# A change to a kernel

A Trainium2 kernel in raw Bass. Each change is traced through the code before it is run; then its result is given, and at the end why.

## The inputs

From the reference program:

~~~python
D_MODEL = 1024
BATCH = 1
SEQ = 1024
DEPTH = 1
HEAD_DIM = 64
A_HEADS = 8
B_HEADS = 8
IDX_HEADS = 8
IDX_DIM = 64
DILATED_PATTERNS = ((128, 1), (512, 4), (2048, 16))
TOPK_MAX = 256
D_A = A_HEADS * HEAD_DIM
D_B = B_HEADS * HEAD_DIM
D_FF = ((8 * D_MODEL + 767) // 768) * 256
ROPE_THETA = 10000.0
RMS_EPS = 1e-6
BLOCK = 128
ATTN_SCALE = HEAD_DIM ** -0.5
IDX_SCALE = (IDX_DIM ** -0.5) * (IDX_HEADS ** -0.5)
IN_SPLITS = (D_A, D_A, D_A, D_B, HEAD_DIM, HEAD_DIM, IDX_HEADS * IDX_DIM, IDX_DIM, IDX_HEADS, D_MODEL, D_MODEL)
IN_OFFSETS = tuple(int(o) for o in np.cumsum(IN_SPLITS)[:-1])
D_IN = int(sum(IN_SPLITS))
MLA_HEADS = 4
MLA_NOPE = 128
MLA_ROPE = 64
MLA_V = 128
Q_LORA = D_MODEL // 4
KV_LORA = D_MODEL // 8
MLA_QK = MLA_NOPE + MLA_ROPE
MLA_WIDTH = MLA_HEADS * MLA_V
DIFF_HEADS = 4
DIFF_D = 64
DIFF_V = 2 * DIFF_D
DIFF_QK_WIDTH = DIFF_HEADS * 2 * DIFF_D
DIFF_WIDTH = DIFF_HEADS * DIFF_V
MIX_WIDTH = MLA_WIDTH + DIFF_WIDTH
D_FF_2 = 4 * D_MODEL
def setup_inputs(seed=0):
    out = dict(first_inputs(seed))
    for name, value in second_inputs(seed + 1).items():
        if name != "x":
            out[name + "_2"] = value
    return out
def setup_inputs(seed=0):
    import zlib
    import numpy as np
    out = dict(_drawn_inputs(seed))
    spreads = {}
    factors = {'norm_mix': 4.861,
     'norm_ffn': 2.951,
     'attn_norm_w_2': 2.816,
     'q_a_norm_w_2': 8.0,
     'kv_a_norm_w_2': 8.0,
     'mla_q_norm_w_2': 8.0,
     'mla_k_norm_w_2': 8.0,
     'diff_q_norm_w_2': 5.674,
     'diff_k_norm_w_2': 6.226,
     'diff_out_norm_w_2': 41.178,
     'mlp_norm_w_2': 9.195}
    for name, (base, spread) in spreads.items():
        noise = np.random.default_rng([zlib.crc32(name.encode()), seed]).standard_normal(out[name].shape)
        drawn = base * np.exp(spread * noise) if base else spread * noise
        out[name] = __import__('jax').numpy.asarray(drawn.astype(out[name].dtype))
    for name, factor in factors.items():
        out[name] = (out[name] * factor).astype(out[name].dtype)
    return out
~~~

## The kernel

This version passes the check below. Parts that the changes do not touch are left out, as marked.

~~~python
from contextlib import ExitStack
import math
import numpy as np
import concourse.bass as bass
from concourse import mybir
F32 = mybir.dt.float32
F32R = mybir.dt.float32r
I32 = mybir.dt.int32
ACT = mybir.ActivationFunctionType
ALU = mybir.AluOpType
AX = mybir.AxisListType
P = 128
T = 1024
D = 1024
QT = T // P
DC = D // P
HALF = 512
CH = P * DC
HD = 64
# ... lines 20 to 23 left out
ATTN_SCALE = HD ** -0.5
# ... lines 25 to 59 left out
    def mark(self, *key, by=1):
        self.count += by
        self.known[key] = self.count
        return self.sem, by
    def at(self, *key):
        return self.sem, self.known.get(key, 1) if self.known is not None else 1
# ... lines 66 to 75 left out
def _emit(nc, ctx, known, a):
    base0 = (nc.sbuf_base + 63) // 64 * 64
    def at(name, offset, shape, dt=F32):
        return nc.alloc_sbuf_tensor_at(name, shape, dt, offset=base0 + offset)
    K = 1024
    G1, G2, WB, M0, X0, R0 = 0, 64 * K, 128 * K, 152 * K, 152 * K + 7424, 184 * K + 7424
    g1h, g1l = at("g1_hi", G1, [P, DC, T], F32R), at("g1_lo", G1 + 32 * K, [P, DC, T], F32R)
    g2h, g2l = at("g2_hi", G2, [P, DC, T], F32R), at("g2_lo", G2 + 32 * K, [P, DC, T], F32R)
    w_raw = [at(f"w_raw{s}", WB + 4 * K * s, [P, CH]) for s in range(2)]
    w_hi = [at(f"w_hi{s}", WB + 8 * K + 4 * K * s, [P, CH], F32R) for s in range(2)]
# ... lines 86 to 92 stand in the diff
    eps_c = at("eps_c", M0 + 6400, [P, 1])
    lam_v = at("lam_v", M0 + 6464, [HD, 8])
    lam_e = at("lam_e", M0 + 6528, [P, 4])
    mn, mnp = at("mn", M0 + 6592, [P, 8]), at("mn_part", M0 + 6624, [P, 8])
    sm = at("sm", M0 + 6656, [P, 8])
    rc = at("rc", M0 + 6720, [P, 8])
    wiT = at("wiT", M0 + 6848, [P, QT, 8])
    tab = at("tab", M0 + 7104, [HD, 4])
    edge, above = at("edge", M0 + 7168, [P, QT]), at("above", M0 + 7200, [P, QT])
    flip, spare = at("flip", M0 + 7232, [P, QT], I32), at("spare", M0 + 7264, [P, QT])
    xres = at("x_res", X0, [P, DC, T])
    ya = at("y_a", X0, [P, 4, T])
    yb = at("y_b", X0 + 16 * K, [P, 4, T])
    cosr, sinr = at("cos_r", R0, [P, T]), at("sin_r", R0 + 4 * K, [P, T])
    rot1, rot2 = at("rot1", R0 + 8 * K, [P, T]), at("rot2", R0 + 12 * K, [P, T])
    qab = [at(f"qa{s}", G2 + 4 * K * s, [P, T]) for s in range(2)]
    kab = [at(f"ka{s}", G2 + 8 * K + 4 * K * s, [P, T]) for s in range(2)]
# ... lines 110 to 132 left out
    tabf, tabh = at("tab_full", M0 + 7296, [HD, 8]), at("tab_hi", M0 + 7328, [HD, 8], F32R)
# ... lines 134 to 154 left out
    mpt = [at(f"mpt{s}", G1 + o * K, [P, HALF]) for s, o in enumerate((12, 14, 44))]
    cqf = [at(f"cqf{s}", X0 + o * K, [P, T]) for s, o in enumerate((12, 20, 24))]
    sqc = [at(f"sq_c{s}", o, [P, T]) for s, o in enumerate((X0 + 16 * K, R0, G2))]
    clh = [at(f"cl_hi{s}", o * K, [P, T], F32R) for s, o in enumerate((32, 92, 100))]
    cll = [at(f"cl_lo{s}", o * K, [P, T], F32R) for s, o in enumerate((40, 96, 104))]
    rkv = at("r_kv", G1 + 48 * K, [P, T])
    cos2, sin2, turned = at("cos_2", G2 + 44 * K, [P, T]), at("sin_2", G2 + 48 * K, [P, T]), at("cos_part", G2 + 60 * K, [P, T])
    swapped = [at(f"sin_part{s}", G2 + o * K, [P, T]) for s, o in enumerate((24, 8))]
    krz, uqz = at("kr_z", G2 + 52 * K, [P, T]), [at(f"uq_z{p}", G2 + (16 + 4 * p) * K, [P, T]) for p in range(2)]
    krb = at("kr_b", X0 + 28 * K, [P, T])
    mqr = [at(f"mqr{p}", X0 + o * K, [P, T]) for p, o in enumerate((20, 24))]
    def by_head(name, first, later, dt=F32):
        bufs = [at(f"{name}_{n}", o, [P, T], dt) for n, o in enumerate((first, later))]
        return [bufs[h > 0] for h in range(4)]
    sqn, mrt = by_head("sqn", G2 + 44 * K, G1 + 52 * K), by_head("mrt", G2 + 48 * K, G1 + 8 * K)
# ... lines 170 to 175 stand in the diff
        return [bufs[n] for n in (0, 1, 0, 2)]
    HI_Q, LO_Q, HI_K, LO_K = (64, 16, 100), (68, 20, 92), (72, 24, 104), (76, 28, 96)
# ... lines 178 to 180 left out
    rq, rk, rkl, rkz = ([at(f"{name}{s}", G2 + (28 * s + o) * K, [P, T], dt) for s in range(2)] for name, o, dt in (
        ("q_rope_hl", 16, F32R), ("k_rope_hh", 20, F32R), ("k_rope_lo", 24, F32R), ("k_rope", 24, F32)))
    mvb = [at(f"mv{s}", G2 + 56 * K + 4 * K * s, [P, QT, P]) for s in range(2)]
# ... lines 184 to 186 left out
    B_AT = {B11: G2, T1: G2 + 8 * K, B21: G2 + 16 * K, T2: G2 + 24 * K, B22: G1, T4: G1 + 8 * K, T3: G1 + 16 * K}
# ... lines 188 to 190 left out
    crow = [at(f"c{r}", G1 + (24 + 4 * r) * K, [P, T]) for r in range(2)]
# ... lines 192 to 210 left out
    def sig(name):
        return Signal(ctx.enter_context(nc.semaphore(name)), known.setdefault(name, {}))
    w_in_dma = [sig(f"w_loaded{s}") for s in range(2)]
    s_whi, s_wlo = sig("w_hi_done"), sig("w_lo_done")
    s_big = sig("big_done")
    s_rel = sig("big_released")
    s_arel = sig("big_read_act")
# ... lines 218 to 246 left out
    s_gt, s_sg = sig("gate_scaled"), sig("gate_done")
    s_mg, s_mgh, s_mgl = sig("merged"), sig("merged_hi"), sig("merged_lo")
# ... lines 249 to 254 stand in the diff
    s_ur = [[sig(f"up_weights_loaded{s}{t}") for t in range(2)] for s in range(2)]
    s_as, s_ah, s_al = sig("weight_sum"), sig("weight_block_hi"), sig("weight_block_lo")
# ... lines 257 to 343 left out
        stage = "lin" if name == "va0" else "rope"
# ... lines 345 to 405 left out
    def attend(units, filler, late, before=None):
# ... lines 407 to 468 left out
    filler, late = {}, {}
# ... lines 470 to 475 left out
    late[3], late[5] = [("lamp",)], [("lam",)]
# ... lines 477 to 485 left out
    for tiles, after in zip(batches[1:], ranks[1:]):
# ... lines 487 to 514 left out
    add("ss", "final")
    add("ss", "attn2")
# ... lines 517 to 526 left out
    add("dv0")
    add("dnorm", "dk", 0)
    add("v_t", "dv0")
# ... lines 530 to 535 stand in the diff
            27: [("uqr",)],
            28: [("mh", 0), ("mn0", "k", 0)],
            29: [("ksum", 0), ("v_t", "mv0"), ("mn0", "q", 0)],
# ... lines 539 to 542 left out
    carry = attend_pairs([(s, ti) for h in range(4) for s in d_steps[h] for ti in range(2)], filler, early, late)
# ... lines 544 to 549 left out
    early, late = {}, {}
    late[2] = [("dsq", "do", 2)]
    early[4] = [("donorm", 2)]
    late[4] = [("dsq", "do", 3)]
    early[6] = [("donorm", 3)]
    for h in range(3):
        u = 8 * h
        late[u] = [("mh", h + 1)]
        late[u + 1] = [("v_t", f"mv{h + 1}"), ("mn0", "q", h + 1)]
        early[u + 3] = [("mn1", "q", h + 1), ("mn2", "q", h + 1)]
# ... lines 560 to 565 stand in the diff
    carry = attend_pairs([(s, ti) for h in range(4) for s in m_steps[h] for ti in range(2)], {}, early, late)
    last_product(carry)
    add("y2split", 3)
    for j in range(DC):
        add("out2", j)
    add("ss", "mlp2")
# ... lines 572 to 577 left out
    for n in reversed([n for n, x in enumerate(S) if x[0] == "donorm" or (x[0] == "dnorm" and x[2])]):
        S.insert(apply_at(n, *S[n]), ("apply", *S[n]))
    def chunk_of(stage, x):
        if stage in ("rope", "lin"):
            return x[0]
        if stage in ("kiwi", "kbvb", "uqr"):
# ... lines 584 to 588 left out
        if stage in ("up", "mh", "out"):
# ... lines 590 to 595 left out
        elif stage in ("mlp1", "mlp2"):
# ... lines 597 to 688 left out
    def nb_of(key):
        return nb["f"] if key == "attn2" else nb["x" if key == "mix" else "r"]
# ... lines 691 to 697 left out
    def out_norm(h):
        return (sqy, rty) if h < 2 else (sqo, rto)
    def ss_of(key):
        return nb_of(key)["ss"]
# ... lines 702 to 728 left out
    def _(pe):
# ... lines 730 to 760 left out
        def passes(out, m, slot, terms, first=0, last=None):
            total = 3 * len(terms)
            for p in range(first, total if last is None else last):
                col, hi, lo, ready = terms[p // 3]
                if ready is not None and p % 3 == 0:
                    pe.wait_ge(*ready)
# ... lines 767 to 771 left out
        def weight_job(name, key, m, terms, by=s_rel, end=True):
# ... lines 773 to 783 left out
        def chunk_terms(xh, xl, n=DC, k0=0, ready=None, col=0):
            return [(col + P * k, xh[:, k0 + k, :], xl[:, k0 + k, :], ready(k) if ready else None) for k in range(n)]
        def full_product(key, by, terms, ready=None):
            out = take(key, by)
            for n, (w, x) in enumerate(terms):
                if ready is not None and n == len(terms) - 1:
                    pe.wait_ge(*ready)
                for h in range(2):
                    ins = pe.matmul(out[:, HALF * h:HALF * h + HALF], w, x[:, HALF * h:HALF * h + HALF],
                                    start=n == 0, stop=n == len(terms) - 1)
# ... lines 794 to 800 stand in the diff
            for b in range(QT // per_bank):
                if tn[0] >= 2:
                    pe.wait_ge(s_te.sem, tn[0] - 1)
# ... lines 804 to 810 left out
        pe.wait_ge(*s_mm.at("ones"))
# ... lines 812 to 817 left out
        for stage, *x in S:
            if stage == "biasrow":
                pe.wait_ge(*s_dv.at("onehot"))
                pe.wait_ge(*s_mm.at("tabr"))
                for q in range(2):
                    out = take(("br", q), s_arel)
                    for b in range(2):
                        ins = pe.matmul(out[0:8, HALF * b:HALF * b + HALF], tabr[:, :],
                                        ohr[:, T * q + HALF * b:T * q + HALF * b + HALF], start=True, stop=True)
                    ins.then_inc(*s_big.mark("br", q))
# ... lines 828 to 834 stand in the diff
                if j >= 3:
                    pe.wait_ge(*s_nl.at("mix", j - 3))
                if j % 3 == 2:
# ... lines 838 to 841 left out
            elif stage == "ss":
# ... lines 843 to 845 left out
                        sum_of_squares(key)
                    continue
                if key in ("q_a", "kv_a"):
# ... lines 849 to 858 stand in the diff
                gh, gl = (g1h, g1l) if norm == "mix" else (g2h, g2l)
                first = name in ("qi0", "dv0")
                weight_job(name, (name,), P, chunk_terms(gh, gl, ready=(lambda k: s_nl.at(norm, k)) if first else None),
                           by=s_arel if stage == "rope" else s_rel)
            elif stage == "ahead":
                weave(x[0])
            elif stage == "begin":
                name = weights_at(stage, x)
                gh, gl = (g2h, g2l) if x[0] == "krope" or (x[0] == "lin" and name[0] in "dc") else (g1h, g1l)
                job.update(name=name, key=(name,), m=P, terms=chunk_terms(gh, gl), done=0, bank=None,
                           by=s_rel if gh is g2h or name[:2] == "va" else s_arel)
            elif stage in ("kiwi", "kbvb"):
                weight_job(stage, (stage,), HD + 8 if stage == "kiwi" else P, chunk_terms(g1h, g1l), by=s_arel)
# ... lines 872 to 877 left out
            elif stage == "v_t":
                name, = x
                src = vf if name[0] == "v" else (dvf if name[0] == "d" else mvf[int(name[2])])
                ready = s_rel.at("mh", int(name[2]), "v") if name[0] == "m" else s_rel.at(name)
                if name == "dv0":
                    ready = s_hn.at("dv0")
# ... lines 884 to 1008 left out
            elif stage in BLOCKED:
# ... lines 1010 to 1032 left out
                for q in range(7):
                    pe.wait_ge(*s_blo.at(out_stage, q))
                    if q == 4:
                        pe.wait_ge(*s_arel.at("ss", key))
# ... lines 1037 to 1051 left out
                for gi, (f0, fn) in enumerate(groups1 if one else groups2):
# ... lines 1053 to 1056 left out
                    if gi == 3 and not one:
                        s_big.count = b1
                        for j in range(DC):
                            pe.wait_ge(s_wlo.sem, w1 + j + 1)
                            pe.wait_ge(*(s_rel.at(stage, j - 2) if j >= 2 else s_rel.at(stage, "part", gi - 1, DC - 2 + j)))
                            ready = (lambda k: s_xlo.at(stage, f0 + k)) if j == 0 else None
                            passes(big[(p0 + j) % 2], P, (w1 + j) % 2, chunk_terms(gh, gl, fn, ready=ready)).then_inc(*s_big.mark(stage, j))
# ... lines 1064 to 1068 left out
                    with pe.Fori(0, DC // 2, 1) as i:
                        for u in range(2):
# ... lines 1071 to 1074 left out
                            ready = (lambda k: s_xlo.at(stage, f0 + k)) if u == 0 else (lambda k: None)
                            passes(big[(p0 + u) % 2], P, (w1 + u) % 2, chunk_terms(gh, gl, fn, ready=ready)).then_inc(s_big.sem, 1)
# ... lines 1077 to 1087 left out
            elif stage in ("mlp1", "mlp2"):
# ... lines 1089 to 1094 left out
                for gi, (f0, fn) in enumerate(groups):
# ... lines 1096 to 1112 left out
                    with pe.Fori(0, n_down // 2, 1) as i:
                        for u in range(2):
                            pe.wait_ge(s_wlo.sem, i * 2 + (w1 + u + 1))
                            pe.wait_ge(s_rel.sem, i * 2 + (r1 + u - 1))
                            ready = (lambda k: (s_mgl.sem, a1 + k + 1) if k >= fn - 2 else None) if u == 0 else (lambda k: None)
                            passes(big[(p0 + u) % 2], P, (w1 + u) % 2, chunk_terms(g1h, g1l, fn, ready=ready)).then_inc(s_big.sem, 1)
# ... lines 1119 to 1128 left out
            elif stage == "dnorm":
                which, h = x
                pe.wait_ge(*s_msq.at(which, h))
                sq, _ = head_norm(which, h)
                full_product(("dnorm", which, h), s_arel, [(blocks[:, :], sq[:, :])])
# ... lines 1134 to 1140 stand in the diff
                    weight_job("uqr", ("uqr", pr), P, terms(pr), end=pr == 1)
            elif stage == "mh":
                h, = x
                q = [(P * k, clh[k][:, :], cll[k][:, :], None) for k in range(2)]
                kv = lambda n: [(P * (2 + n), clh[2][:, :], cll[2][:, :], s_nl.at("c", 2))]
                weight_job(f"mh{h}", ("mh", h, "q"), P, q, end=False)
                weight_job(f"mh{h}", ("mh", h, "k"), P, kv(0), end=False)
# ... lines 1148 to 1155 stand in the diff
        pt_log = []
        def split(w):
# ... lines 1158 to 1163 left out
            act.activation(w_hi[w % 2][:, 0:n], w_raw[w % 2][:, 0:n], ACT.Copy).then_inc(*s_whi.mark(w))
        def norm(key, j, xj, ready, gain, dest, free=(), scale=1.0):
            act.wait_ge(*ready)
# ... lines 1167 to 1169 left out
            n = nb_of(key)
            last = key in ("ffn", "mlp2") and j == DC - 1
            for part in ("square", "hi") if last else ("hi", "square"):
                if part == "hi" and dest is not None:
                    act.activation(dest, xj, ACT.Copy, scale=gains[:, g:g + 1]).then_inc(*s_nh.mark(key, j))
                if part == "square":
                    if j >= 2:
                        act.wait_ge(*(s_ssd if key == "attn2" else s_ss).at(key, j - 2))
                    act.activation(n["sq"][j % 2][:, :], xj, ACT.Square, scale=scale).then_inc(*s_sq.mark(key, j))
        def weight_hi(stage, q, n):
# ... lines 1180 to 1187 left out
            act.activation(ah[q][:, :], az[q][:, :] if src is None else src, ACT.Copy).then_inc(*s_ah.mark(stage, q, n))
        def read_bank(key, dest, width, free=()):
# ... lines 1190 to 1195 left out
            act.activation(dest, src, ACT.Copy).then_inc(*s_te.mark(*key))
            tn[0] += 1
        def root(key, mean, dest, free=(), final=None):
# ... lines 1199 to 1205 left out
            act.activation(dest, big[pair[key]][:, :], ACT.Ln, scale=mean, bias=eps_c[:, :]).then_inc(*s_arel.mark(*key))
            act.wait_ge(*s_arel.at(*key))
# ... lines 1208 to 1211 left out
        def take_out(key, rows):
# ... lines 1213 to 1218 left out
            act.activation(zb[0:rows, :], big[pair[key]][0:rows, :], ACT.Copy).then_inc(*s_arel.mark(*key))
            swap_log.append(key)
        exps, scales = [], []
        def scale_next():
# ... lines 1223 to 1225 left out
            for lane, i, m in lanes(st, 0):
                p, c = st["prob"][0][n % 2][:, lane, 0:keys(st, i)], 4 * (n % 2) + 2 * lane
                act.activation(p, p, ACT.Copy, scale=rc[:, c:c + 1]).then_inc(*s_nrm.mark(s, lane))
        def exp_next():
            if exps:
                key, ready, p, c = exps.pop(0)
                act.wait_ge(*s_rel.at(*ready))
                act.activation(p, p, ACT.Exp, scale=-1.0, bias=mn[:, c:c + 1], accum_out=sm[:, c:c + 1]).then_inc(*s_ex.mark(*key))
        act.wait_ge(*s_mm.at("ones"))
        for stage, *x in S:
# ... lines 1236 to 1247 left out
            if stage == "gate":
# ... lines 1249 to 1255 left out
                act.activation(gst(j)[:, :], big[pair[(name,)]][:, :], ACT.Copy).then_inc(*s_arel.mark(name))
            if stage == "iparts":
# ... lines 1258 to 1261 left out
                for m in range(2):
                    r = slice(HD * m, HD * m + HD)
                    act.activation(qst[c % 2][m][r, :], qab[c % 2][r, :], ACT.Copy).then_inc(*s_ih.mark(c, m))
            elif stage == "kparts":
                act.wait_ge(*s_dup.at("kiwi"))
                act.activation(kih[:, :], kib[:, :], ACT.Copy).then_inc(*s_ih.mark("k"))
            elif stage == "biasrow":
                for q in range(2):
                    act.wait_ge(*s_big.at("br", q))
                    act.activation(brow[:, T * q:T * q + T], big[pair[("br", q)]][0:8, :], ACT.Copy).then_inc(*s_arel.mark("br", q))
            elif stage == "lam":
                act.wait_ge(*s_big.at("lam"))
                act.activation(lam_e[:, 0:2], big[pair[("lam",)]][:, 0:2], ACT.Exp).then_inc(*s_arel.mark("lam"))
# ... lines 1275 to 1281 left out
            elif stage == "ss" and x[0] == "attn2":
                t, u = nb["r"]["sq"]
                act.wait_ge(*s_rel.at("ss", "attn2"))
                act.activation(u[:, :], t[:, :], ACT.Ln, scale=1 / D, bias=eps_c[:, :]).then_inc(*s_arel.mark("ln", "attn2"))
                act.wait_ge(*s_arel.at("ln", "attn2"))
                act.activation(u[:, :], u[:, :], ACT.Exp, scale=-0.5).then_inc(*s_r.mark("ss", "attn2"))
# ... lines 1288 to 1303 left out
            elif stage == "idx":
                c, = x
                for hh in range(2):
                    for i in range(2, QT):
# ... lines 1308 to 1312 left out
                        act.activation(rel[rn[0] % 2][:, 0:n], big[pair[key]][:, 0:n], ACT.Relu).then_inc(*s_arel.mark(*key))
# ... lines 1314 to 1357 left out
            elif stage in blocked_outs:
# ... lines 1359 to 1378 left out
                else:
# ... lines 1380 to 1395 left out
                    act.activation(bh[T2][:, jj, :], bz[T2][:, jj, :], ACT.Copy).then_inc(*s_bh.mark(stage, T2, jj))
                    if j == DC - 1:
                        weight_hi(mlp, S4, 0)
            elif stage in BLOCKED:
# ... lines 1400 to 1407 left out
                def read(m, q, dest, scale=1.0):
                    act.wait_ge(s_st.sem, st0 + 7 * m + q + 1)
                    act.activation(dest, tbank[q][:, :], ACT.Copy, scale=scale).then_inc(*s_ar.mark(stage, m, q))
                def act_hi(gi, k):
# ... lines 1412 to 1414 left out
                    act.activation(gh[:, k, :], gl[:, k, :].bitcast(F32), ACT.Copy).then_inc(*s_mgh.mark(stage, f))
                for m in range(NJ):
# ... lines 1417 to 1422 left out
                    else:
                        act.wait_ge(*s_r.at("ss", "ffn" if one else "mlp2"))
                    read(m, 0, crow[1][:, 0:HALF])
                    read(m, 1, crow[1][:, HALF:T], -1.0)
                    if m == 0:
                        act.wait_ge(*s_bf.at(out_stage, T4))
                        act.activation(bh[T4][:, :, :], bz[T4][:, :, :], ACT.Copy).then_inc(*s_bh.mark(out_stage, T4))
# ... lines 1430 to 1432 left out
                        act.activation(bh[T3][:, :, :], bz[T3][:, :, :], ACT.Copy).then_inc(*s_bh.mark(out_stage, T3))
# ... lines 1434 to 1478 left out
            elif stage in ("mlp1", "mlp2"):
# ... lines 1480 to 1482 left out
                for gi, (f0, fn) in enumerate(groups1 if one else groups2):
# ... lines 1484 to 1492 left out
                    with act.Fori(0, n_up // 2, 1) as i:
                        for u in range(2):
# ... lines 1495 to 1497 left out
                            act.activation(w_hi[sl][:, :], w_raw[sl][:, :], ACT.Copy).then_inc(s_whi.sem, 1)
# ... lines 1499 to 1501 left out
                            elif one:
                                act.wait_ge(s_rel.sem, i * 2 + (r0 + 2))
                                act.activation(g1h[:, i, :], tact[:, :], ACT.Copy).then_inc(s_mgh.sem, 1)
                            else:
                                act.wait_ge(s_dv.sem, i * 2 + (v0 + u + 1))
                                act.activation(g1h[:, i * 2 + u, :], tact[:, :], ACT.Copy).then_inc(s_mgh.sem, 1)
# ... lines 1508 to 1517 left out
                    else:
                        l1 = [w_in_dma[s].base("before", w1) for s in range(2)]
                        s_whi.count += DC
                        with act.Fori(0, DC // 2, 1) as i:
                            for u in range(2):
# ... lines 1523 to 1525 left out
                                act.activation(w_hi[sl][:, :], w_raw[sl][:, :], ACT.Copy).then_inc(s_whi.sem, 1)
            elif stage == "dsq" and x[0] != "do":
                which, h = x
                z = (dqb if which == "dq" else dkb)[h % 2]
                sq, _ = head_norm(which, h)
# ... lines 1531 to 1533 left out
                elif h >= 2:
                    act.wait_ge(*s_big.at("donorm", h - 2))
                act.activation(sq[:, :], z[:, :], ACT.Square).then_inc(*s_msq.mark(which, h))
            elif stage == "dsq":
                _, h = x
                act.wait_ge(*s_oe.at(d_steps[h][-1]))
                if h == 3:
                    act.wait_ge(*s_big.at("donorm", 2))
                elif h < 2:
                    act.wait_ge(*s_big.at("dnorm", "dk", h + 1))
                act.activation(out_norm(h)[0][:, :], yd[:, h, :], ACT.Square).then_inc(*s_msq.mark("do", h))
# ... lines 1545 to 1554 left out
            elif stage == "mn0":
# ... lines 1556 to 1558 left out
                sqz, mrz = norm_bufs(which, h)
                if n == 1:
                    act.wait_ge(*s_big.at("ss", "q_a"))
                elif n:
                    act.wait_ge(*s_big.at("mn", *mnorms[n - 1]))
# ... lines 1564 to 1567 left out
                        act.wait_ge(*s_hn.at("mk", h - 1))
                    act.activation(mrt[h][r, :], mqr[h // 2][r, :], ACT.Square)
                else:
# ... lines 1571 to 1576 stand in the diff
                if which == "q":
                    r = slice(HD * (h % 2), HD * (h % 2) + HD)
                    ins = act.activation(rq[h % 2][r, :], qrt[h][r, :], ACT.Copy)
                else:
                    ins = act.activation(rk[h % 2][:, :], rkz[h % 2][:, :], ACT.Copy)
                ins.then_inc(*s_mhi.mark(which, "rope", h))
                act.wait_ge(*s_hn.at(f"m{which}", h))
                hi, z = (qnh, qz) if which == "q" else (knh, kz)
                act.activation(hi[h][:, :], z[h][:, :], ACT.Copy).then_inc(*s_mhi.mark(which, h))
            elif stage == "mn2":
                which, h = x
                n = mnorms.index((which, h))
                root(("mn", which, h), 1 / MLA_QK, norm_bufs(which, h)[1][:, :],
                     [s_hn.at(*(("m" + mnorms[n - 1][0], mnorms[n - 1][1])))] if n > 1 else [])
            if stage == "cnorm":
# ... lines 1592 to 1595 left out
                act.activation(clh[n][:, :], cqf[n][:, :], ACT.Copy, scale=gains[:, g:g + 1]).then_inc(*s_nh.mark("c", n))
                if n == 1:
                    act.wait_ge(*s_rel.at(*final_score(d_steps[2][-1])))
                act.activation(sqc[n][:, :], cqf[n][:, :], ACT.Square).then_inc(*s_sq.mark("c", n))
    @block.vector
    def _(dve):
# ... lines 1602 to 1606 left out
        def rope(key, z, rows, ready):
# ... lines 1608 to 1615 left out
            dve.wait_ge(*ready)
            dve.tensor_tensor(rot1[0:rows, :], z[0:rows, :], cosr[0:rows, :], ALU.mult).then_inc(*s_cos.mark(*key))
        def norm_lo(key, j, xj, gain, hi, lo):
            g = GAINS[gain][0] + j
            dve.wait_ge(*s_nh.at(key, j))
            dve.scalar_tensor_tensor(out=lo, in0=xj, scalar=gains[:, g:g + 1], in1=hi.bitcast(F32), op0=ALU.mult,
                                     op1=ALU.subtract).then_inc(*s_nl.mark(key, j))
        def block_operands(stage, key, j):
            jj = j % 4
            gain = lambda at_j: gains[:, GAINS[key][0] + at_j:GAINS[key][0] + at_j + 1]
            def half_lo(q, at_j, part):
                dve.wait_ge(*s_bh.at(stage, q, at_j % 4))
                dve.scalar_tensor_tensor(out=bl[q][:, at_j % 4, :], in0=xres[:, at_j, part], scalar=gain(at_j),
                                         in1=bh[q][:, at_j % 4, :].bitcast(F32), op0=ALU.mult,
                                         op1=ALU.subtract).then_inc(*s_blo.mark(stage, q))
            if j < 4:
                dve.tensor_tensor(bz[T1][:, jj, :], xres[:, j, 0:HALF], xres[:, j, HALF:T],
                                  ALU.subtract).then_inc(*s_bf.mark(stage, T1, jj))
                half_lo(B11, j, slice(0, HALF))
            else:
# ... lines 1636 to 1640 left out
                dve.tensor_tensor(bl[T1][:, jj, :], bz[T1][:, jj, :], bh[T1][:, jj, :].bitcast(F32),
                                  ALU.subtract).then_inc(*s_blo.mark(stage, T1))
                half_lo(B21, j, slice(0, HALF))
            if j == DC - 1:
                for n in range(4):
                    half_lo(B22, 4 + n, slice(HALF, T))
                for q, at_j in ((T4, 4), (T3, 0)):
                    for n in range(4):
                        dve.scalar_tensor_tensor(out=bz[q][:, n, :], in0=xres[:, at_j + n, 0:HALF], scalar=gain(at_j + n),
                                                 in1=bz[T2][:, n, :], op0=ALU.mult,
                                                 op1=ALU.subtract).then_inc(*s_bf.mark(stage, q))
        def sum_squares_2(j):
            sq, total = nb_of("attn2")["sq"][j % 2][:, :], ss_of("attn2")[:, :]
            dve.wait_ge(*s_sq.at("attn2", j))
            if j == 0:
                dve.tensor_copy(total, sq).then_inc(*s_ssd.mark("attn2", j))
            else:
                dve.wait_ge(*s_ssd.at("attn2", j - 1))
                dve.tensor_tensor(total, total, sq, ALU.add).then_inc(*s_ssd.mark("attn2", j))
# ... lines 1660 to 1664 left out
        def out_copied(j):
            dve.wait_ge(*s_big.at("yout", j))
            if j >= 2:
                dve.wait_ge(*s_out[j % 2].at(j - 2))
# ... lines 1669 to 1675 stand in the diff
                dve.wait_ge(*s_cst[3].at())
                g = GAINS["dout"][0]
                step(dve.tensor_scalar(gains[:, g:g + 1], gains[:, g:g + 1], 1.0 - LAM_INIT, None, ALU.mult), "gain")
                g, ga, gb = (GAINS[n][0] for n in ("both", "final", "attn2"))
                step(dve.tensor_tensor(gains[:, g:g + DC], gains[:, ga:ga + DC], gains[:, gb:gb + DC], ALU.mult), "gains")
                dve.tensor_tensor(lam_v[:, 4:6], lam_v[:, 0:4:2], lam_v[:, 1:4:2], ALU.mult).then_inc(*s_mm.mark("lamp"))
            elif stage == "biasrow":
                dve.wait_ge(*s_cst[0].at())
# ... lines 1684 to 1690 stand in the diff
                dve.tensor_tensor(tabr[32:HD, :], tabf[32:HD, :], tabh[32:HD, :].bitcast(F32),
                                  ALU.subtract).then_inc(*s_mm.mark("tabr"))
            elif stage == "lam":
                dve.wait_ge(*s_arel.at("lam"))
                dve.scalar_tensor_tensor(out=lam_e[:, 2:3], in0=lam_e[:, 1:2], scalar=LAM_INIT, in1=lam_e[:, 0:1],
                                         op0=ALU.subtract, op1=ALU.subtract).then_inc(*s_fin.mark("lam"))
# ... lines 1697 to 1713 left out
            elif stage == "ss":
                key, = x
                t, u = nb["r"]["sq"]
                if key == "final":
                    dve.wait_ge(*s_r.at("ss", key))
                    step(dve.tensor_tensor(t[:, :], r_fin[:, :], r_fin[:, :], ALU.mult), "r_fin squared")
                elif key == "attn2":
                    dve.wait_ge(*s_big.at("ss", key))
                    dve.tensor_tensor(t[:, :], big[pair[("ss", key)]][:, :], t[:, :], ALU.mult).then_inc(*s_rel.mark("ss", key))
                    dve.wait_ge(*s_r.at("ss", key))
                    step(dve.tensor_tensor(r_rep[:, :], r_fin[:, :], u[:, :], ALU.mult), "r of both")
                else:
                    dve.wait_ge(*s_r.at("ss", key))
# ... lines 1727 to 1760 left out
            elif stage == "cnorm":
# ... lines 1762 to 1764 left out
                dve.scalar_tensor_tensor(out=cll[n][:, :], in0=cqf[n][:, :], scalar=gains[:, g:g + 1], in1=clh[n][:, :].bitcast(F32),
                                         op0=ALU.mult, op1=ALU.subtract).then_inc(*s_nl.mark("c", n))
# ... lines 1767 to 1786 left out
            elif stage == "idx":
                c, = x
                dve.wait_ge(*s_te.at("t", "wi", 0))
                for hh in range(2):
                    for i in range(2, QT):
# ... lines 1792 to 1796 left out
                        dve.wait_ge(*s_arel.at(*key))
# ... lines 1798 to 1803 left out
            elif stage == "iparts":
                c, = x
                for m in range(2):
                    r = slice(HD * m, HD * m + HD)
                    dve.wait_ge(*s_ih.at(c, m))
                    dve.tensor_tensor(qil[c % 2][r, :], qab[c % 2][r, :], qst[c % 2][m][r, :].bitcast(F32),
                                      ALU.subtract).then_inc(*s_il.mark(c, m))
            elif stage == "kparts":
                dve.wait_ge(*s_ih.at("k"))
                dve.tensor_tensor(kil[:, :], kib[:, :], kih[:, :].bitcast(F32), ALU.subtract).then_inc(*s_il.mark("k"))
# ... lines 1814 to 1826 left out
            elif stage == "topk":
                if x[0] <= late_pieces < x[1] or x[0] == late_pieces:
                    dve.wait_ge(*s_rot.at("qb2"))
                for n in range(x[0], x[1]):
# ... lines 1831 to 1865 left out
                    else:
# ... lines 1867 to 1870 left out
                        dve.scalar_tensor_tensor(out=tie, in0=order, scalar=spare[:, i:i + 1], in1=tie, op0=ALU.is_gt,
                                                 op1=ALU.mult).then_inc(*s_tk.mark("late", i))
                        dve.wait_ge(*s_tk.at("late", i))
# ... lines 1874 to 1948 left out
            elif stage in ("ysplit", "y2split"):
                for j in x or range(DC):
                    if stage == "y2split":
                        src, hi, lo, key = (ym[:, j, :] if j < 4 else yd[:, j - 4, :]), g1h[:, j, :], g1l[:, j, :], ("y2", j)
                    else:
                        src, hi, lo, key = (ya[:, j, :] if j < 4 else yb[:, j - 4, :]), g2h[:, j, :], g2l[:, j, :], (j,)
# ... lines 1955 to 1976 left out
            elif stage in BLOCKED:
# ... lines 1978 to 1983 left out
                def block_lo(q):
                    dve.wait_ge(*(s_bh.at(out_stage, q, 3) if q == T2 else s_bh.at(out_stage, q)))
                    dve.wait_ge(*s_bf.at(out_stage, T3))
                    dve.tensor_tensor(bl[q][:, :, :], bz[q][:, :, :], bh[q][:, :, :].bitcast(F32),
                                      ALU.subtract).then_inc(*s_blo.mark(out_stage, q))
# ... lines 1989 to 1996 left out
                def act_lo(gi, k):
# ... lines 1998 to 2000 left out
                    dve.tensor_tensor(gl[:, k, :], gl[:, k, :].bitcast(F32), gh[:, k, :].bitcast(F32),
                                      ALU.subtract).then_inc(*s_xlo.mark(stage, f))
# ... lines 2003 to 2117 left out
            elif stage == "x1":
# ... lines 2119 to 2121 left out
                dve.wait_ge(*s_sq.at("attn2", j))
                dve.scalar_tensor_tensor(out=xj, in0=xj, scalar=gains[:, gcol:gcol + 1], in1=r_fin[:, :], op0=ALU.mult,
                                         op1=ALU.mult).then_inc(*s_hn.mark("x1", j))
            elif stage == "apply" or (stage == "dnorm" and not x[1]):
# ... lines 2126 to 2131 left out
                else:
                    h, = x
                    key, gain, z, out = ("donorm", h), "dout", yd[:, h, :], ("do", h)
                rt = head_norm(which, h)[1] if stage == "dnorm" else out_norm(h)[1]
# ... lines 2136 to 2139 left out
            elif stage == "ksum" or (stage == "mn0" and x != ["k", 0]):
                which, h = x if stage == "mn0" else ("k", 0)
                r = slice(HD * (h % 2), HD * (h % 2) + HD)
                rows = r if which == "q" else slice(0, HD)
# ... lines 2144 to 2149 stand in the diff
                g = GAINS[f"m{which}_r"][0]
                mrz = norm_bufs(which, h)[1]
                if which == "q":
# ... lines 2153 to 2164 left out
            elif stage == "mn3" and x[0] == "k":
                h = x[1]
                dve.wait_ge(*s_mhi.at("k", "rope", h))
                dve.tensor_tensor(rkl[h % 2][:, :], rkz[h % 2][:, :], rk[h % 2][:, :].bitcast(F32), ALU.subtract).then_inc(*s_mlk.mark("k", h))
                dve.wait_ge(*s_mhi.at("k", h))
                dve.tensor_tensor(knl[h][:, :], kz[h][:, :], knh[h][:, :].bitcast(F32), ALU.subtract).then_inc(*s_mlk.mark("kr", h))
    @block.gpsimd
    def _(pool):
        def split(w):
# ... lines 2174 to 2177 left out
            pool.tensor_tensor(w_lo[s][:, 0:n], w_raw[s][:, 0:n], w_hi[s][:, 0:n].bitcast(F32), ALU.subtract).then_inc(*s_wlo.mark(w))
# ... lines 2179 to 2183 left out
        def weight_lo(stage, n, q):
# ... lines 2185 to 2189 left out
            pool.tensor_tensor(al[q][:, :], az[q][:, :] if src is None else src, ah[q][:, :].bitcast(F32),
                               ALU.subtract).then_inc(*s_al.mark(stage, n, q))
# ... lines 2192 to 2209 left out
        def add_squares(key, j):
# ... lines 2211 to 2214 left out
            sq = n["sq"][j % 2][:, :]
# ... lines 2216 to 2244 left out
        for stage, *x in S:
# ... lines 2246 to 2251 left out
            elif stage == "gate":
                z, name = gst(x[0]), chunk_of(stage, x)
                pool.wait_ge(*s_arel.at(name))
# ... lines 2255 to 2268 left out
            elif stage == "mn3" and x[0] == "q":
# ... lines 2270 to 2273 left out
                pool.tensor_tensor(qrl[h][r, :], qrt[h][r, :], rq[h % 2][r, :].bitcast(F32), ALU.subtract).then_inc(*s_mlq.mark("rope", h))
                pool.wait_ge(*s_mhi.at("q", h))
                pool.wait_ge(*s_mlq.at("rope", h))
                pool.tensor_tensor(qnl[h][:, :], qz[h][:, :], qnh[h][:, :].bitcast(F32), ALU.subtract).then_inc(*s_mlq.mark("q", h))
            elif stage == "up":
                j, = x
                pool.wait_ge(*s_mgh.at("m", j))
                pool.tensor_tensor(g1l[:, j, :], ta[:, :], g1h[:, j, :].bitcast(F32), ALU.subtract).then_inc(*s_mgl.mark("m", j))
# ... lines 2282 to 2305 left out
            elif stage in ("mlp1", "mlp2"):
                one = stage == "mlp1"
                for gi, (f0, fn) in enumerate(groups1 if one else groups2):
# ... lines 2309 to 2316 left out
                    with pool.Fori(0, n_up // 2, 1) as i:
                        for u in range(2):
                            sl = (w0 + u + 1) % 2
                            pool.wait_ge(s_whi.sem, i * 2 + (w0 + u + 2))
                            pool.tensor_tensor(w_lo[sl][:, :], w_raw[sl][:, :], w_hi[sl][:, :].bitcast(F32),
                                               ALU.subtract).then_inc(s_wlo.sem, 1)
# ... lines 2323 to 2325 left out
                            elif one:
                                pool.wait_ge(s_mgh.sem, i + (h0 + 1))
                                pool.tensor_tensor(g1l[:, i, :], tact[:, :], g1h[:, i, :].bitcast(F32),
                                                   ALU.subtract).then_inc(s_mgl.sem, 1)
# ... lines 2330 to 2610 left out
~~~

## The check

Each version is built for the chip and then run in the instruction-level simulator with its race detector on. The run must end, and the outputs must be finite and agree with the reference within bounds. A version can fail by a data race, a semaphore race, a deadlock, NaN or inf, wrong values, a read of memory that it has not written, or a refusal by the build. The simulator fills memory that was never written with NaN and refuses most reads of bytes that still belong to an earlier tile.

## Change 1, to the kernel above

~~~diff
--- before.py
+++ after.py
@@ -86,7 +86,7 @@
     w_lo = [at(f"w_lo{s}", WB + 16 * K + 4 * K * s, [P, CH], F32R) for s in range(2)]
     r_rep = at("r_rep", M0, [P, T])
     ident = at("ident_sb", M0 + 4096, [P, P])
-    ones = at("ones_sb", M0 + 4608, [P, P])
+    ones, ones_r = (at(n, M0 + 4608, [P, P], dt) for n, dt in (("ones_sb", F32), ("ones_r", F32R)))
     blocks = at("blocks_sb", M0 + 5120, [P, P])
     causal = at("causal_sb", M0 + 5632, [P, P])
     gains = at("gains", M0 + 6144, [P, 58])
@@ -170,6 +170,9 @@
     qrt, qrl = (by_head(n, G2 + 52 * K, G1 + 56 * K, dt) for n, dt in (("q_rope", F32), ("q_rope_lo", F32R)))
     sqk, mrk = at("sqn_k", X0 + 16 * K, [P, T]), at("mrt_k", G2 + 8 * K, [P, T])
     norm_bufs = lambda which, h: (sqk, mrk) if (which, h) == ("k", 0) else (sqn[h], mrt[h])
+    sqn_lo, mrt_hi = by_head("sqn_lo", G2 + 44 * K, G1 + 52 * K, F32R), by_head("mrt_hi", G2 + 48 * K, G1 + 8 * K, F32R)
+    sqk_lo, mrk_hi = at("sqn_k_lo", X0 + 16 * K, [P, T], F32R), at("mrt_k_hi", G2 + 8 * K, [P, T], F32R)
+    norm_parts = lambda which, h: (sqk_lo, mrk_hi) if (which, h) == ("k", 0) else (sqn_lo[h], mrt_hi[h])
     mvf = by_head("mv_f", R0, G1 + 36 * K)
     def per_head(name, offsets, dt=F32R):
         bufs = [at(f"{name}{n}", o * K, [P, T], dt) for n, o in enumerate(offsets)]
@@ -249,6 +252,7 @@
     s_yh, s_yl = sig("y_hi"), sig("y_lo")
     s_mm, s_msq = sig("max_prepared"), sig("head_squares")
     s_hn = sig("head_normed")
+    s_sqh, s_sql = sig("head_squares_hi"), sig("head_squares_lo")
     s_mhi, s_mlq, s_mlk, s_mlo = sig("head_hi"), sig("query_lo"), sig("key_lo"), sig("query_rope_lo_placed")
     s_ptu = sig("pt_used")
     s_bf, s_bh, s_blo = sig("block_formed"), sig("block_hi"), sig("block_lo")
@@ -530,6 +534,7 @@
     early = {8 * h + 6: [("dnorm", "dk", h + 1)] for h in range(3)}
     filler[24] = [("krope", "kr", ("tables", "b2"))]
     early[24] = [("cnorm", "cq0")]
+    early[30] = [("mnh", "k", 0), ("mnh", "q", 0)]
     mnorms = [(q, h) for h in range(4) for q in "qk"]
     late = {25: [("cnorm", "cq1"), ("cnorm", "ckv")],
             26: [("ss", "q_a"), ("ss", "kv_a")],
@@ -560,6 +565,9 @@
         early.setdefault(u + 4, []).extend([("mn0", "k", h + 1), ("mn3", "q", h + 1)])
         early[u + 5] = [("mn1", "k", h + 1), ("mn2", "k", h + 1)]
         late[u + 5] = [("mn3", "k", h + 1)]
+    for h in range(3):
+        late.setdefault(8 * h + 2, []).append(("mnh", "q", h + 1))
+        late.setdefault(8 * h + 4, []).append(("mnh", "k", h + 1))
     late[25] = [("y2split", 4), ("y2split", 5)]
     late[27] = [("y2split", 6), ("y2split", 7)]
     late[29] = [("y2split", 0), ("y2split", 1), ("y2split", 2)]
@@ -794,7 +802,7 @@
             ins.then_inc(*s_big.mark(*key))
         def sum_of_squares(key):
             pe.wait_ge(*s_ss.at(key, DC - 2))
-            full_product(("ss", key), s_arel, [(ones[:, :], ss_of(key)[:, :]), (ones[:, :], nb_of(key)["sq"][(DC - 1) % 2][:, :])],
+            full_product(("ss", key), s_arel, [(ones_r[:, :].bitcast(F32), ss_of(key)[:, :]), (ones_r[:, :].bitcast(F32), nb_of(key)["sq"][(DC - 1) % 2][:, :])],
                          ready=s_sq.at(key, DC - 1))
         def to_tokens(name, src, r0, m, ready, per_bank):
             pe.wait_ge(*ready)
@@ -828,7 +836,7 @@
             elif stage == "lam":
                 pe.wait_ge(*s_mm.at("lamp"))
                 out = take(("lam",), s_arel)
-                pe.matmul(out[:, 0:2], ones[0:HD, :], lam_v[:, 4:6], start=True, stop=True).then_inc(*s_big.mark("lam"))
+                pe.matmul(out[:, 0:2], ones_r[0:HD, :].bitcast(F32), lam_v[:, 4:6], start=True, stop=True).then_inc(*s_big.mark("lam"))
             elif stage == "xin":
                 j, = x
                 pe.wait_ge(*s_xl[j].at("xin", j))
@@ -849,10 +857,10 @@
                     parts = (0, 1) if key == "q_a" else (2,)
                     for n in parts:
                         pe.wait_ge(*s_sq.at("c", n))
-                    full_product(("ss", key), s_arel, [(ones[:, :], sqc[n][:, :]) for n in parts])
+                    full_product(("ss", key), s_arel, [(ones_r[:, :].bitcast(F32), sqc[n][:, :]) for n in parts])
                     continue
                 pe.wait_ge(*(s_ssd if key == "attn2" else s_ss).at(key, DC - 1))
-                full_product(("ss", key), s_rel if key == "attn2" else s_arel, [(ones[:, :], ss_of(key)[:, :])])
+                full_product(("ss", key), s_rel if key == "attn2" else s_arel, [(ones_r[:, :].bitcast(F32), ss_of(key)[:, :])])
             elif stage in ("rope", "lin"):
                 name, = x
                 norm = "mix" if name[:2] in ("qi", "va", "qa", "ka", "qb") else "attn2"
@@ -1134,7 +1142,7 @@
             elif stage == "donorm":
                 h, = x
                 pe.wait_ge(*s_msq.at("do", h))
-                full_product(("donorm", h), s_arel, [(ones[:, :], out_norm(h)[0][:, :])])
+                full_product(("donorm", h), s_arel, [(ones_r[:, :].bitcast(F32), out_norm(h)[0][:, :])])
             elif stage == "uqr":
                 terms = lambda pr: [(2 * P * k + P * pr, clh[k][:, :], cll[k][:, :], s_nl.at("c", k)) for k in range(2)]
                 for pr in range(2):
@@ -1148,8 +1156,10 @@
                 weight_job(f"mh{h}", ("mh", h, "v"), P, kv(1))
             elif stage == "mn1":
                 which, h = x
-                pe.wait_ge(*s_mm.at("mn", which, h))
-                full_product(("mn", which, h), s_arel, [(ones[:, :], norm_bufs(which, h)[0][:, :])])
+                lo, hi = norm_parts(which, h)
+                pe.wait_ge(*s_sqh.at("mn", which, h))
+                full_product(("mn", which, h), s_arel, [(ones_r[:, :], hi[:, :]), (ones_r[:, :], lo[:, :])],
+                             ready=s_sql.at("mn", which, h))
     @block.scalar
     def _(act):
         tn, pn, rn = [0], [0], [0]
@@ -1571,6 +1581,10 @@
                     act.wait_ge(*(s_hn.at("mq", h) if h else s_rot.at("uqr", 0)))
                     act.activation(mrz[0:HD, :], krb[0:HD, :], ACT.Square)
                 act.activation(sqz[:, :], (qz if which == "q" else kz)[h][:, :], ACT.Square).then_inc(*s_msq.mark(which, h))
+            elif stage == "mnh":
+                which, h = x
+                act.wait_ge(*s_mm.at("mn", which, h))
+                act.activation(norm_parts(which, h)[1][:, :], norm_bufs(which, h)[0][:, :], ACT.Copy).then_inc(*s_sqh.mark("mn", which, h))
             elif stage == "mn3":
                 which, h = x
                 act.wait_ge(*s_hn.at(f"m{which}r", h))
@@ -1669,7 +1683,9 @@
             for h in range(2):
                 ins = dve.tensor_copy(yst[j % 2][:, 4 * h:4 * h + 4, :].rearrange("p i m -> p (i m)"), (tbank, obank)[j % 2][h][:, :])
             ins.then_inc(*s_rel.mark("yout", j))
-        dve.memset(ones[:, :], 1.0)
+        dve.memset(ones_r[:, :].bitcast(F32), 1.0).then_inc(*s_mm.mark("ones_set"))
+        dve.wait_ge(*s_mm.at("ones_set"))
+        dve.tensor_copy(ones_r[:, :], ones[:, :])
         dve.memset(eps_c[:, :], EPS).then_inc(*s_mm.mark("ones"))
         for stage, *x in S:
             if stage == "lamp":
@@ -1684,7 +1700,7 @@
                 dve.wait_ge(*s_mm.at("ones"))
                 step(dve.tensor_copy(ohr[:, :], oh[:, :]), "onehot")
                 for n in range(4):
-                    ins = dve.tensor_scalar(tabf[:, 2 * n:2 * n + 2], ones[0:HD, 0:2], tab[:, n:n + 1], 1.0 / ATTN_SCALE, ALU.mult, ALU.mult)
+                    ins = dve.tensor_scalar(tabf[:, 2 * n:2 * n + 2], ones_r[0:HD, 0:2].bitcast(F32), tab[:, n:n + 1], 1.0 / ATTN_SCALE, ALU.mult, ALU.mult)
                 step(ins, "tf")
                 step(dve.tensor_copy(tabh[:, :], tabf[:, :]), "th")
                 dve.tensor_copy(tabr[0:32, :], tabf[0:32, :])
@@ -2144,6 +2160,11 @@
                 dve.wait_ge(*s_msq.at(which, h))
                 sqz, mrz = norm_bufs(which, h)
                 dve.tensor_tensor(sqz[rows, :], sqz[rows, :], mrz[rows, :], ALU.add).then_inc(*s_mm.mark("mn", which, h))
+            elif stage == "mnh":
+                which, h = x
+                lo, hi = norm_parts(which, h)
+                dve.wait_ge(*s_sqh.at("mn", which, h))
+                dve.tensor_tensor(lo[:, :], norm_bufs(which, h)[0][:, :], hi[:, :].bitcast(F32), ALU.subtract).then_inc(*s_sql.mark("mn", which, h))
             elif stage == "mn2":
                 which, h = x
                 dve.wait_ge(*s_r.at("mn", which, h))
~~~

### Trace

1. Hunk by hunk.
 - Line 86: `ones` becomes two tensors, `ones_sb` (F32) and `ones_r` (F32R), both at `M0 + 4608`, [P, P].
 - Line 170: `sqn_lo`, `mrt_hi`, `sqk_lo` and `mrk_hi` are F32R names over the offsets of `sqn`, `mrt`, `sqk` and `mrk`; `norm_parts` picks a (lo, hi) pair.
 - Line 249: semaphores `s_sqh` and `s_sql`.
 - Lines 530 and 560: stage `mnh` enters `early[30]` for head 0, and `late[8h+2]` (q) and `late[8h+4]` (k) for heads 1 to 3.
 - Lines 794, 828, 849 and 1134: PE operand `ones` becomes `ones_r[...].bitcast(F32)`.
 - Line 1148: `mn1` becomes two F32R terms, hi then lo.
 - Line 1571: ACT `mnh` writes hi.
 - Line 1669: the set-up memset goes through `ones_r` bitcast, then a wait, then a `tensor_copy` from `ones` to `ones_r`.
 - Line 1684: `tabf` reads `ones_r` bitcast.
 - Line 2144: DVE `mnh` writes lo.

2. Offsets of the new aliases. `sqn_lo` uses `G2 + 44 * K` and `G1 + 52 * K`, the numbers of `sqn`. `mrt_hi` uses `G2 + 48 * K` and `G1 + 8 * K`, those of `mrt`. `sqk_lo` is `X0 + 16 * K` and `mrk_hi` is `G2 + 8 * K`. F32R and F32 are both 4 bytes, so each covers the same 4 KiB per partition. No space is added.

3. Schedule, heads 1 to 3. For h=0: `late[1]` holds `mn0 q 1`, `late[2]` holds `mnh q 1`, `early[3]` holds `mn1` and `mn2`. Then `early[4]` holds `mn0 k 1`, `late[4]` holds `mnh k 1`, `early[5]` holds `mn1 k 1`. For h=1 the same runs at 9, 10, 11, 12, 12, 13; for h=2 at 17, 18, 19, 20, 20, 21. `setdefault(...).append` keeps the earlier entries `late[2]` and `late[4]`. Head 0: `ksum 0` and `mn0 q 0` are in `late[29]`, and `mnh` is in `early[30]`. The lines that place `mn1` for head 0 are left out. The order closes for heads 1 to 3.

4. Can hi overwrite the second partial before DVE has read it? DVE does `sqz[rows] += mrz[rows]` and marks `s_mm` ("mn", which, h). ACT does `act.wait_ge(*s_mm.at("mn", which, h))`, then writes `norm_parts(...)[1]`, the bytes of `mrz`, from `sqz`. The add has completed by then. Closed by that wait.

5. Can lo be formed too early, or in the wrong place? DVE waits `s_sqh.at("mn", which, h)`, reads `norm_bufs(...)[0]` and hi, and writes lo over the bytes of `sqz`. ACT has finished reading `sqz` when `s_sqh` rises. The operation is elementwise over identical addresses, so in-place use is sound. The F32 name `sqz` is read before the F32R name `sqn_lo` is written over it.

6. PE side of `mn1`. `pe.wait_ge(*s_sqh.at(...))` precedes `full_product`; with two terms, `ready` is waited at n == 1, before lo is read. `start` is n == 0 and `stop` is n == 1, on halves 0:512 and 512:1024, so the first half takes hi, then lo, then stops. By value 1·hi + 1·lo rebuilds the sum of squares. Both operands are F32R. Closed.

7. Reuse of the buffers. `root` for `mn2` writes `norm_bufs(...)[1]`, the bytes of hi, from `big[pair[key]]`; it reads the bank of the finished product, and the printed `mn0` waits `s_big.at("mn", *mnorms[n - 1])` before `sqz` is written again. The product's mark follows the reads of both parts. Hi now fills all 128 rows of `mrt` where only `r` was used by the squares; for head 0 those bytes are also `sin_2` and, for k, `sin_part1`. Their last-reader waits are partly left out. That point cannot be settled, and no fault is shown.

8. Semaphore values. In `s_mm`, `ones_set` is a new first count, so "ones" becomes 2 if those are the first two marks. All printed marks of `s_mm` are on DVE, and waits take values from `known`. `s_sqh` is marked on ACT only and `s_sql` on DVE only. Each has one incrementing engine. No semaphore race appears.

9. The set-up on DVE, as printed:
 `dve.memset(ones_r[:, :].bitcast(F32), 1.0).then_inc(*s_mm.mark("ones_set"))`
 `dve.wait_ge(*s_mm.at("ones_set"))`
 `dve.tensor_copy(ones_r[:, :], ones[:, :])`
 The Trainium skill's VectorE page says that a same-engine read-after-write is not made safe by the pipeline drain; the semaphore wait here supplies that order. Order is closed.

10. Who writes `ones` before it is read? Under the name `ones_sb` the old `dve.memset(ones[:, :], 1.0)` is removed. The only writer of those 512 bytes per partition before that read is now the memset through `ones_r`. The `tensor_copy` reads them through `ones`, a separate tensor from `nc.alloc_sbuf_tensor_at`. No printed line writes `ones`.

11. Do matching bytes save it? In silicon terms the bytes hold 1.0 in every partition, and the copy would yield 1.0. The check, however, refuses most reads of bytes that still belong to another tile. After the memset the bytes belong to `ones_r`; `ones` has never received them. The other printed overlays keep to own-name reads: `rkz` is read before `rkl` is written, and `gl` is read back by `gl[...].bitcast(F32)`. The diff itself moves every printed later reader of `ones` to `ones_r`, all but `mn1` as `ones_r[...].bitcast(F32)`, which fits bytes owned by `ones_r`. The read in the copy is the one that was not moved.

12. Remaining operands. `ones_r[0:HD, :].bitcast(F32)` with `lam_v[:, 4:6]`, and `ones_r[0:HD, 0:2].bitcast(F32)` in `tensor_scalar`, are F32 views read under the writing name. `biasrow` still waits `s_mm.at("ones")`, marked on the `eps_c` memset after the copy. These close.

13. Weighing. The split of the squares holds together in order and value. The weak place is the third DVE instruction of the kernel: `tensor_copy` reads `ones`, whose bytes were written only as `ones_r`. It runs on every schedule and before any other engine passes the wait on "ones", so it is met first. The forecast is a refused read of another tensor's data. Doubt remains only if the check judges by bytes alone, in which case the version would likely pass.

Verdict before the run: it reads memory that it has not written, or goes out of bounds (chance of passing: 40 in 100).

### Result

The version read memory that it had not written, or went out of bounds.

~~~text
RuntimeError: Attempt to read data for sbuf tensor ones_sb_61 (id: 18) accessed memory that's potentially conflicting with
  - ones_r_62 (line 79, 
~~~

## Trying a fix

Steps 9 to 11 found it. `ones_sb_61` is the tensor that the set-up `dve.tensor_copy(ones_r[:, :], ones[:, :])` reads, and `ones_r_62`, with its cut `line 79`, is the conflicting owner of the bytes. The copy has to read through the name that the memset wrote.

~~~diff
--- before.py
+++ after.py
@@ -1686,5 +1686,5 @@
         dve.memset(ones_r[:, :].bitcast(F32), 1.0).then_inc(*s_mm.mark("ones_set"))
         dve.wait_ge(*s_mm.at("ones_set"))
-        dve.tensor_copy(ones_r[:, :], ones[:, :])
+        dve.tensor_copy(ones_r[:, :], ones_r[:, :].bitcast(F32))
         dve.memset(eps_c[:, :], EPS).then_inc(*s_mm.mark("ones"))
         for stage, *x in S:
~~~

Memset, copy and every later printed reader now use `ones_r`, and the wait on `ones_set` still orders the in-place copy after the memset. No count or byte of space changes. The first fault stopped the run at set-up, so the head-0 `mnh` stage could still show another: it fills all rows of `mrt` over `sin_2`, and the placement of its `mn1` is left out. That is the main doubt; a pass is more likely. Chance of passing: 72 in 100.

The patched version passed the check.

The patched version passed, so the refused read is gone and step 7's doubt about `sin_2` showed no fault in the simulator. The patch only quiets the check: the same copy reads and writes the same bytes, now under one name. It gives up no overlap and no part of the change. Filling through `ones` instead and leaving the copy alone is another place to mend, untested. The patched version was not run on a chip.

## Why change 1 failed

The deciding rule is the check's own, and the message confirms it for this copy: most reads through one tensor of bytes that another tensor holds are refused, whatever values they contain. A wait orders two instructions and does not change the owner. Before the change `ones` was the only tensor that the printed lines declare at `M0 + 4608`; `dve.memset(ones[:, :], 1.0)` filled it and the printed readers used that name.

On a chip the failing copy would, by the code, read the 1.0 just written to the same addresses, after a completion wait, and write it back unchanged. Only the checker objects (not run on a chip).

The trace in hindsight. The forecast was right. Steps 10 and 11 decided it. The result settles step 13's doubt whether "the check judges by bytes alone": it does not. The readers that step 11 says are moved recount correctly, with `mn1` moved to `ones_r[:, :]` without the bitcast. Step 7 rested on left-out lines about `sin_2` and `sin_part1`; the patched version passed with those hunks unchanged, so the simulator met no fault there. Its "only `r` was used by the squares" is wrong for the keys of heads 1 and 3: there `r` is rows 64 to 127, while the key's squares use rows 0 to 63 (`mrz[0:HD, :]`, and `rows` in the add).

To carry over. When a change lays two tensors over the same bytes, of different dtype or not, check for each read that the last write went through the same tensor, since a wait orders the accesses but does not pass the bytes from one name to the other.
